# Two-layer trunk: attention, state-space scan, memory attention, gated merge, feed-forward

A Trainium2 kernel in raw Bass, and a series of changes to it. Each change is traced through the code, then its result is given.

SP streams weight chunks from DRAM into four `raw` slots, ACT writes each half's high part to `hi`, DVE writes the remainder to `lo`, and PE multiplies both parts into PSUM banks. Each layer runs five phases, BR, GLU, G, WO and FF, most of them hardware loops over turns, with two layer norms. ACT and DVE take product tiles out of PSUM; DVE also runs the state-space scan and most of the norm arithmetic, and GpSimd builds the masks. The engines are ordered by counting semaphores alone: inside the layers most wait values are computed from layer, turn and chunk or tile numbers, and several semaphores start with a credit. A setup part on DVE prepares identities, scaled rows and scan tables before the layers start.

## The inputs

The reference program's inputs, by name, type and shape:

~~~text
x: float32 [1, 256, 2048]
mem: float32 [1, 256, 2048]
w_in: float32 [2, 2048, 10240]
b_in: float32 [2, 10240]
sb_w_out: float32 [2, 1024, 2048]
ssm_lambda_re: float32 [2, 32, 64]
ssm_lambda_im: float32 [2, 32, 64]
ssm_log_dt: float32 [2, 32]
ssm_b_re: float32 [2, 32, 64, 16]
ssm_b_im: float32 [2, 32, 64, 16]
ssm_c_re: float32 [2, 32, 16, 64]
ssm_c_im: float32 [2, 32, 16, 64]
ssm_d: float32 [2, 512]
ssm_w_glu: float32 [2, 512, 1024]
ssm_w_out: float32 [2, 512, 2048]
mem_w_kv: float32 [2, 2048, 1024]
mem_w_out: float32 [2, 512, 2048]
w_o: float32 [2, 2048, 2048]
ln1_g: float32 [2, 2048]
ln1_b: float32 [2, 2048]
ffn_w_gate_up: float32 [2, 2048, 11264]
ffn_w_down: float32 [2, 5632, 2048]
ln2_g: float32 [2, 2048]
ln2_b: float32 [2, 2048]
~~~

## The kernel

This version passes the check below. Parts that the changes do not touch are left out, as marked.

~~~python
from contextlib import ExitStack
import numpy as np
import concourse.bass as bass
from concourse import mybir
F32 = mybir.dt.float32
F32R = mybir.dt.float32r
BF16 = mybir.dt.bfloat16
I32 = mybir.dt.int32
ACT = mybir.ActivationFunctionType
ALU = mybir.AluOpType
AX_X = mybir.AxisListType.X
P = 128
T = 256
TT = T // P
D = 2048
KD = D // P
DEPTH = 2
HEADS = 8
SBW = HEADS * P
SSMW = 512
GROUPS = 32
STATE = 64
GC = 16
MEMW = 512
IN_W = 3 * SBW + SSMW + MEMW + 3 * D
D_FF = 5632
SCALE = float(P) ** -0.5
ALPHA = float((2 * DEPTH) ** 0.25)
EPS = 1e-5
CHUNK = 2048
HALF = CHUNK // 2
RAWS = 4
HLS = 4
PHASES = {
    "BR": (4, [0, 1, 2, 3, 0, 1, 2, 3, 0, 1], [4] + [1] * 9),
    "GLU": (1, [0, 1], [4, 4]),
    "G": (16, [0, 1, 2, 3], [1, 1, 1, 3]),
    "WO": (2, [0, 1, 2, 3] * 2, [1] * 8),
    "FF": (11, [0, 1, 2, 3] * 3, [1] * 12),
}
ORDER = ["BR", "GLU", "G", "WO", "FF"]
TILES = {"BR": 10, "GLU": 8, "G": 6, "WO": 0, "FF": 8}
def _bases(per_turn):
    base, total = {}, 0
    for ph in ORDER:
        base[ph] = total
        total += PHASES[ph][0] * per_turn[ph]
    return base, total
CH_BASE, CH_LAYER = _bases({ph: len(PHASES[ph][1]) for ph in ORDER})
TILE_BASE, TILE_LAYER = _bases(TILES)
FILL_BASE = {s: _bases({ph: sum(d for q, d in zip(*PHASES[ph][1:]) if q == s) for ph in ORDER})
             for s in range(RAWS)}
CH_ALL = DEPTH * CH_LAYER
def chunk_no(ph, l, i, c):
    return i * len(PHASES[ph][1]) + (l * CH_LAYER + CH_BASE[ph] + c)
def tile_no(ph, l, i, k):
    return i * TILES[ph] + (l * TILE_LAYER + TILE_BASE[ph] + k)
def filled(ph, l, i, c):
    _, slots, dmas = PHASES[ph]
    s = slots[c]
    base, total = FILL_BASE[s]
    per = sum(d for q, d in zip(slots, dmas) if q == s)
    upto = sum(d for q, d in zip(slots[:c + 1], dmas) if q == s)
    return i * (16 * per) + 16 * (l * total + base[ph] + upto)
# ... lines 65 to 73 left out
HALF_CREDIT = HLS
TILE_CREDIT = 2
ROWS_CREDIT = 4
LN_STEPS = 13
def trunk(nc, x, mem, w_in, b_in, sb_w_out, lam_re_d, lam_im_d, log_dt_d, b_re_d, b_im_d, c_re_d,
# ... lines 79 to 81 left out
    with ctx:
        def sb(name, shape, dt=F32, stack=ctx):
            return stack.enter_context(nc.sbuf_tensor(name, shape, dt))
        def sem(name):
            return ctx.enter_context(nc.semaphore(name))
        memT_save = nc.dram_tensor("memT_save", (P, KD * 2 * T), F32, kind="Internal").ap()
        tab_save = nc.dram_tensor("tab_save", (DEPTH * 4, P, 4 * P), F32, kind="Internal").ap()
# ... lines 89 to 175 left out
        bank = [ctx.enter_context(nc.psum_tensor(f"bank{b}", [P, 512], F32)) for b in range(8)]
        BU, Z, S, VO, Y = (bank[2], bank[3]), bank[4], bank[5], bank[6], bank[7]
        raw_full = [sem(f"raw_full{s}") for s in range(RAWS)]
        hi_ready, lo_ready, half_done = sem("hi_ready"), sem("lo_ready"), sem("half_done")
        first_out, tile_out, rows_out = sem("first_out"), sem("tile_out"), sem("rows_out")
        x_in, mem_in, par_in, ssm_in = sem("x_in"), sem("mem_in"), sem("par_in"), sem("ssm_in")
        masks, consts = sem("masks"), sem("consts")
        par_T, par_out = sem("par_T"), sem("par_out")
        init_T, init_hi, init_lo = sem("init_T"), sem("init_hi"), sem("init_lo")
        setup = sem("setup")
        tab_T, tab_out = sem("tab_T"), sem("tab_out")
        tab_saved = [sem("tab_saved0"), sem("tab_saved1")]
        memT_saved, memT_full, tab_full = sem("memT_saved"), sem("memT_full"), sem("tab_full")
        pw_ready, pads = sem("pw_ready"), sem("pads")
        bu_done, bu_copied, ks_step, y_done = sem("bu_done"), sem("bu_copied"), sem("ks_step"), sem("y_done")
        gelu_step, gelu_act = sem("gelu_step"), sem("gelu_act")
        z_done, soft_act, sp_step, tri_done, w_ready = (sem("z_done"), sem("soft_act"), sem("sp_step"),
                                                        sem("tri_done"), sem("w_ready"))
        vt_done, v_copied, attn_done = sem("vt_done"), sem("v_copied"), sem("attn_done")
        s_done, sm_step, p_exp = sem("s_done"), sem("sm_step"), sem("p_exp")
        pt_done, pt_copied, o_hi, o_lo = sem("pt_done"), sem("pt_copied"), sem("o_hi"), sem("o_lo")
        glu_th, glu_m, glu_hi, glu_lo = sem("glu_th"), sem("glu_m"), sem("glu_hi"), sem("glu_lo")
        gate_th, merge_step, merge_hi, merge_lo = (sem("gate_th"), sem("merge_step"), sem("merge_hi"),
                                                   sem("merge_lo"))
# ... lines 200 to 204 left out
        def bias_col(l, tile):
            return par[:, l, bass.ds(tile, 1)]
        def norm_cols(l, which, k):
            if which == 0:
                return par[:, l, 80 + k:81 + k], par[:, l, 96 + k:97 + k]
            return par[:, 2, 32 * l + k:32 * l + k + 1], par[:, 2, 32 * l + 16 + k:32 * l + 17 + k]
        def rows_no(ph, l, i, n, m):
            return (l * 96 + (8 if ph == "FF" else 0) + 2 * n + m) + i * (8 if ph == "FF" else 4)
        def next_chunk(ph, l, i, c):
            if c + 1 < len(PHASES[ph][1]):
                return ph, l, i, c + 1
            if PHASES[ph][0] > 1:
                return ph, l, i + 1, 0
            return ORDER[ORDER.index(ph) + 1], l, 0, 0
        block = ctx.enter_context(nc.Block())
        @block.sync
        def _(sp):
            sp.dma_start(rows[:], x.rearrange("b (m p) d -> p (b m) d", p=P)).then_inc(x_in, 16)
            for l in range(DEPTH):
                for src, at, n in ((b_in[l], 0, 80), (ln1_g[l], 80, 16), (ln1_b[l], 96, 16),
                                   (ssm_d[l], 112, 4)):
                    sp.dma_start(par_nat[at:at + n, l, :], src.rearrange("(n c) -> n c", c=P)).then_inc(par_in, 16)
                for src, at in ((ln2_g[l], 0), (ln2_b[l], 16)):
                    sp.dma_start(par_nat[32 * l + at:32 * l + at + 16, 2, :],
                                 src.rearrange("(n c) -> n c", c=P)).then_inc(par_in, 16)
            sp.dma_start(mem_rows[:], mem.rearrange("b (m p) d -> p (b m) d", p=P)).then_inc(mem_in, 16)
            def load(ph, l, i, c, pieces):
                g = chunk_no(ph, l, i, c)
                sp.wait_ge(lo_ready, g * 2 + (HALF_CREDIT + 2 - 2 * reuse_distance(ph, c)))
                slot = PHASES[ph][1][c]
                for dst, src in pieces(raw[:, slot, :]):
                    sp.dma_start(dst, src).then_inc(raw_full[slot], 16)
            def columns(w, col, parts=1):
                view = w.rearrange("(k p) n -> p k n", p=P)
                return lambda r: [(r.rearrange("p (k n) -> p k n", n=P)[:, k:k + KD // parts, :],
                                   view[:, k:k + KD // parts, bass.ds(col, P)]) for k in range(0, KD, KD // parts)]
            for l in range(DEPTH):
                with sp.Fori(0, 4) as i:
                    w = w_in[l]
                    cols = [(w, (i + 3 * SBW // P) * P), (w, i * 256), (w, i * 256 + SBW), (w, (i + (3 * SBW + SSMW) // P) * P),
                            (w_kv[l], i * P), (w, i * 256 + 2 * SBW), (w, i * 256 + P), (w, i * 256 + SBW + P),
                            (w, i * 256 + 2 * SBW + P), (w_kv[l], i * P + MEMW)]
                    for c, (src, col) in enumerate(cols):
                        load("BR", l, i, c, columns(src, col, PHASES["BR"][2][c]))
                for c in range(2):
                    gv = w_glu[l].rearrange("(k p) (ab t n) -> t p k ab n", p=P, ab=2, n=P)
                    def pieces(r, c=c, gv=gv):
                        rr = r.rearrange("p (t k ab n) -> p t k ab n", t=2, k=4, ab=2)
                        return [(rr[:, t, :, ab], gv[2 * c + t][:, :, ab]) for t in range(2) for ab in range(2)]
                    load("GLU", l, 0, c, pieces)
                with sp.Fori(0, 16) as i:
                    for b in range(3):
                        load("G", l, i, b, columns(w_in[l], (i + (3 * SBW + SSMW + MEMW + b * D) // P) * P))
                    def pieces(r):
                        rr = r.rearrange("p (k n) -> p k n", n=P)
                        at, got = 0, []
                        for w in (sb_w_out[l], ssm_w_out[l], mem_w_out[l]):
                            v = w.rearrange("(k p) n -> p k n", p=P)
                            k = v.shape[1]
                            got.append((rr[:, at:at + k, :], v[:, :, bass.ds(i * P, P)]))
                            at += k
                        return got
                    load("G", l, i, 3, pieces)
                def block_rows(w, k0, col, n=4):
                    v = w.rearrange("(k p) n -> p k n", p=P)
                    return lambda r: [(r.rearrange("p (k n) -> p k n", n=512), v[:, k0, col])]
# ... lines 271 to 274 left out
                with sp.Fori(0, 11) as i:
                    for f in range(4):
                        load("FF", l, i, 2 * f, columns(w_gu[l], i * 512 + f * P))
                        load("FF", l, i, 2 * f + 1, columns(w_gu[l], i * 512 + (D_FF + f * P)))
                    for n in range(4):
                        load("FF", l, i, 8 + n, block_rows(w_down[l], bass.ds(i * 4, 4),
                                                           slice(512 * n, 512 * n + 512)))
            sp.wait_ge(lo_ready, 2 * CH_ALL + HALF_CREDIT)
            for j, v in enumerate((ln2_g[DEPTH - 1], ln2_b[DEPTH - 1])):
                sp.dma_start(raw[:, j, :], bass.AP(tensor=v.tensor, offset=v.offset, ap=[[0, P], [1, D]])
                             ).then_inc(gb_in, 16)
            for m in range(TT):
                sp.wait_ge(affine_rows, 8 * m + 8)
                sp.dma_start(out[0, m * P:(m + 1) * P, :], rows[:, m, :]).then_inc(stored, 16)
            sp.wait_ge(stored, 16 * TT)
        @block.gpsimd
        def _(pool):
            pool.memset(ident[:], 0.0).then_inc(masks, 1)
            pool.memset(ntri[:], -1.0).then_inc(masks, 1)
# ... lines 294 to 305 left out
                               pattern=[[-1, P]], channel_multiplier=1).then_inc(masks, 1)
        @block.scalar
        def _(act):
            def hi_half(ph, l, i, c, h):
                slot = PHASES[ph][1][c]
                gh = chunk_no(ph, l, i, c) * 2 + h
                if h == 0:
                    act.wait_ge(raw_full[slot], filled(ph, l, i, c))
                act.wait_ge(half_done, gh + 1)
                act.activation(hi[:, hl_slot(ph, c, h), :],
                               raw[:, slot, h * HALF:(h + 1) * HALF], ACT.Copy).then_inc(hi_ready, 1)
            def split_next(ph, l, i, c):
                nxt = next_chunk(ph, l, i, c)
                for h in range(2):
                    if nxt[3] == 0:
                        slot = PHASES[nxt[0]][1][0]
                        gh = chunk_no(ph, l, i, c) * 2 + 2 + h
                        if h == 0:
                            act.wait_ge(raw_full[slot], filled(*nxt))
                        act.wait_ge(half_done, gh + 1)
                        act.activation(hi[:, hl_slot(ph, c + 1, h), :], raw[:, slot, h * HALF:(h + 1) * HALF],
                                       ACT.Copy).then_inc(hi_ready, 1)
                    else:
                        hi_half(ph, l, i, c + 1, h)
            def first_half(ph, l, i, k, src, ready, bias=None, scale=1.0):
                t = tile_no(ph, l, i, k)
                act.wait_ge(half_done, ready)
# ... lines 333 to 338 left out
            def done(ph, l, i, c, h=1):
                return chunk_no(ph, l, i, c) * 2 + (h + 1 + HALF_CREDIT)
# ... lines 341 to 347 left out
                                  bass.AP(tensor=v.tensor, offset=v.offset + g2, ap=[[0, 64], [2, 16]]),
                                  allow_slow_non_contiguous=True).then_inc(ssm_in, 16)
                for j, d in enumerate((b_re_d, b_im_d)):
                    act.dma_start(b_nat[:, j, 16 * l:16 * l + 16, :],
                                  d[l].rearrange("(j g) p c -> (g p) j c", g=2)).then_inc(ssm_in, 16)
                for j, d in enumerate((c_re_d, c_im_d)):
                    act.dma_start(c_nat[:, j, 4 * l:4 * l + 4, :],
                                  d[l].rearrange("(q g) c p -> (g c) q p", g=8)).then_inc(ssm_in, 16)
            act.wait_ge(par_T, 1)
            act.activation(par[:, 0:2, 0:116], bank[0][:, 0:2 * P].rearrange("p (a c) -> p a c", a=2)[:, :, 0:116],
                           ACT.Copy).then_inc(par_out, 1)
            act.activation(par[:, 2, 0:64], bank[0][:, 2 * P:2 * P + 64], ACT.Copy).then_inc(par_out, 1)
            for k in range(2 * KD):
                dst = xs if k < KD else mT
                act.wait_ge(init_T, k + 1)
                act.activation(dst[:, k % KD, 0:T], bank[4 + k % 4][:, 0:T], ACT.Copy).then_inc(init_hi, 1)
                if k == KD:
                    for h in range(2):
                        hi_half("BR", 0, 0, 0, h)
            act.wait_ge(init_lo, 2 * KD)
            act.dma_start(memT_save, mT[:].rearrange("p k t -> p (k t)").bitcast(F32)).then_inc(memT_saved, 16)
            for q in range(8):
# ... lines 370 to 379 left out
            def norm(l, which):
                v = 2 * l + which
                for k in range(KD):
                    g, b = norm_cols(l, which, k)
                    if k % 2:
                        act.wait_ge(ln_T, 16 * v + k + 1)
                        if k >= 4:
                            act.wait_ge(xs_lo, 16 * v + k - 3)
                        act.activation(xf[:, k % 4, :], bank[4 + k % 4][:, 0:T], ACT.Identity, bias=b, scale=g
                                       ).then_inc(aff_act, 1)
                        act.wait_ge(aff_act, 8 * v + k // 2 + 1)
                    else:
                        act.wait_ge(aff_dve, 8 * v + k // 2 + 1)
                    act.activation(xs[:, k, 0:T], xf[:, k % 4, :], ACT.Copy).then_inc(xs_hi, 1)
                for n in range(4):
                    act.wait_ge(rebuilt, 8 * v + 2 * n + 1)
                    act.activation(rows[:, 0, 512 * n:512 * n + 512], bank[2 * n][:, :], ACT.Copy, scale=ALPHA
                                   ).then_inc(resid_act, 1)
            for l in range(DEPTH):
                with act.Fori(0, 4) as i:
                    n = i + 4 * l
                    def tile(c, bias_tile=None, scale=1.0, bias=None):
                        if bias is None and bias_tile is not None:
                            bias = bias_col(l, bias_tile)
                        first_half("BR", l, i, c, bank[c % 2], done("BR", l, i, c), bias, scale)
                    def copy_bu(j):
                        act.wait_ge(bu_done, n * 4 + (j + 1))
                        act.wait_ge(y_done, n * 4 + (j + 3))
                        act.activation(scan_a[:, j % 2, :, P:P + T],
                                       BU[j % 2][:, :].rearrange("p (r t) -> p r t", r=2), ACT.Copy
                                       ).then_inc(bu_copied, 1)
# ... lines 411 to 418 left out
                    def weights(e):
                        act.wait_ge(tri_done, n * 2 + (e + 2))
                        act.wait_ge(attn_done, n * 3 + (3 + e))
                        act.activation(w_t[:], Z[:, 0:384], ACT.Exp).then_inc(w_ready, 1)
                    def copy_v(k, dst, freed):
                        act.wait_ge(vt_done, n * 3 + (k + 4))
                        act.wait_ge(attn_done, n * 3 + freed)
                        act.activation(dst[:].rearrange("p a c -> p (a c)"), VO[:, 0:T], ACT.Copy
                                       ).then_inc(v_copied, 1)
                    def out_hi(k, dst):
                        act.wait_ge(attn_done, n * 3 + (k + 4))
                        act.activation(dst, VO[:, T:2 * T], ACT.Copy).then_inc(o_hi, 1)
                    act.wait_ge(y_done, n * 4 + 4)
                    act.dma_start(tab[:, 0].rearrange("p a c -> p (a c)"),
# ... lines 433 to 465 left out
                    act.wait_ge(attn_done, n * 3 + 2)
                    act.activation(probT[:].rearrange("p a c -> p (a c)"), S[:, :], ACT.Copy).then_inc(pt_copied, 1)
                    copy_bu(3)
                    split_next("BR", l, i, 9)
# ... lines 470 to 478 left out
                    act.wait_ge(gelu_step, n * 5 + 9)
                    act.activation(gT[:, bass.ds(i, 1), 0:T], gel_t[:], ACT.Copy, scale=0.5).then_inc(gelu_act, 1)
                for c in range(2):
                    split_next("GLU", l, 0, c)
                    for h in range(2):
# ... lines 484 to 488 left out
                        act.wait_ge(glu_m, 4 * l + t + 1)
                        act.activation(ssmT[:, t, 0:T], acc[:], ACT.Copy, scale=0.5).then_inc(glu_hi, 1)
                if l == 0:
                    act.wait_ge(memT_saved, 16)
                with act.Fori(0, 16) as i:
# ... lines 494 to 502 left out
                    act.wait_ge(merge_step, n * 5 + 10)
                    act.activation(mT[:, bass.ds(i, 1), 0:T], acc[:], ACT.Copy, scale=0.5).then_inc(merge_hi, 1)
                with act.Fori(0, 2) as i:
                    for c in range(8):
# ... lines 507 to 509 left out
                def ffn_turn(i, last):
                    n = i + 11 * l
                    for c in range(12):
                        if not (last and last_l and c == 11):
                            split_next("FF", l, i, c) if not (last and c == 11) else split_into_next_layer()
                        if c < 8:
                            f = c // 2
                            first_half("FF", l, i, c, bank[2 * (f % 2) + c % 2], done("FF", l, i, c))
                            if c % 2:
# ... lines 519 to 521 left out
                                act.wait_ge(ffn_step, n * 8 + (2 * f + 2 + 4))
                                act.activation(mT[:, f, 0:T], hh[:, f % 2, :], ACT.Copy).then_inc(ffn_hi, 1)
                def split_into_next_layer():
                    for h in range(2):
                        hi_half("BR", l + 1, 0, 0, h)
# ... lines 527 to 534 left out
        def _(dve):
            dve.sem_inc(half_done, HALF_CREDIT)
            dve.sem_inc(lo_ready, HALF_CREDIT)
            dve.sem_inc(tile_out, TILE_CREDIT)
            dve.sem_inc(rows_out, ROWS_CREDIT)
            for s, v in ((y_done, 4), (bu_copied, 2), (ks_step, 1), (gelu_step, 5), (sp_step, 2), (tri_done, 1),
                         (attn_done, 3), (w_ready, 1), (v_copied, 1), (vt_done, 3), (z_done, 1), (s_done, 1),
                         (pt_copied, 1), (sm_step, 5), (pt_done, 1), (o_lo, 1), (merge_step, 5), (merge_lo, 1),
                         (ffn_step, 4), (ffn_lo, 2)):
                dve.sem_inc(s, v)
            dve.memset(b_blk[:].rearrange("p a q c -> p (a q c)"), 0.0).then_inc(consts, 1)
            dve.wait_ge(masks, 10)
            dve.tensor_copy(ident_r[:], ident[:]).then_inc(consts, 1)
            dve.tensor_copy(ident_b[:], ident[:]).then_inc(consts, 1)
            def lo_half(slot, s, h, gh):
                dve.wait_ge(hi_ready, gh + 1)
                dve.tensor_tensor(lo[:, s, :], raw[:, slot, h * HALF:(h + 1) * HALF], hi[:, s, :].bitcast(F32),
                                  ALU.subtract).then_inc(lo_ready, 1)
            def split_next(ph, l, i, c):
                nxt = next_chunk(ph, l, i, c)
                slot = PHASES[nxt[0]][1][nxt[3]]
                for h in range(2):
                    lo_half(slot, hl_slot(ph, c + 1, h), h, chunk_no(ph, l, i, c) * 2 + (2 + h))
            def take(ph, l, i, k, src, dst, scale=1.0):
                t = tile_no(ph, l, i, k)
                dve.wait_ge(first_out, t + 1)
                dve.scalar_tensor_tensor(out=dst, in0=src[:, T:2 * T], scalar=scale, in1=tmp[:, k % 2, :],
                                         op0=ALU.mult, op1=ALU.add).then_inc(tile_out, 1)
            for k in range(2 * KD):
                dst = xs if k < KD else mT
                dve.wait_ge(init_hi, k + 1)
                dve.tensor_tensor(dst[:, k % KD, T:2 * T], bank[4 + k % 4][:, 0:T],
                                  dst[:, k % KD, 0:T].bitcast(F32), ALU.subtract).then_inc(init_lo, 1)
                if k == KD:
                    for h in range(2):
                        lo_half(0, h, h, h)
            dve.wait_ge(init_T, KD)
            dve.tensor_scalar(rows[:], rows[:], ALPHA, None, ALU.mult).then_inc(consts, 1)
            step = [0]
            def link(ins):
                step[0] += 1
                ins.then_inc(setup, 1)
                dve.wait_ge(setup, step[0])
            def V(k):
                return sc[:, k, :]
            def ts(dst, a, s1, s2=None, op0=ALU.mult, op1=None):
                link(dve.tensor_scalar(dst, a, s1, s2, op0, op1) if op1 else dve.tensor_scalar(dst, a, s1, None, op0))
            def tt(dst, a, b, op):
                link(dve.tensor_tensor(dst, a, b, op))
            def stt(dst, a, s, b, op0, op1):
                link(dve.scalar_tensor_tensor(out=dst, in0=a, scalar=s, in1=b, op0=op0, op1=op1))
            MAGIC = 12582912.0
            def exp(dst, src, k, r):
                ts(V(r), V(src), -87.0, 88.7, ALU.max, ALU.min)
                ts(V(k), V(r), 1.4426950408889634, MAGIC, ALU.mult, ALU.add)
                ts(V(k), V(k), -MAGIC, None, ALU.add)
                stt(V(r), V(k), -0.693359375, V(r), ALU.mult, ALU.add)
                stt(V(r), V(k), 2.12194440e-4, V(r), ALU.mult, ALU.add)
                ts(V(dst), V(r), 1.0 / 5040)
                for c in (1.0 / 720, 1.0 / 120, 1.0 / 24, 1.0 / 6, 0.5, 1.0):
                    stt(V(dst), V(dst), c, V(r), ALU.add, ALU.mult)
                ts(sci[:, 0, :], V(k), 127.0, 8388608.0, ALU.add, ALU.mult)
                stt(V(dst), V(dst), 1.0, sci[:, 0, :].bitcast(F32), ALU.add, ALU.mult)
            dve.wait_ge(ssm_in, 16 * 16)
            dve.wait_ge(consts, 1)
            exp(3, 2, 4, 5)
            tt(V(6), V(0), V(3), ALU.mult)
            tt(V(7), V(1), V(3), ALU.mult)
            exp(8, 6, 4, 5)
            ts(V(4), V(7), 0.6366197723675814, MAGIC, ALU.mult, ALU.add)
            ts(V(4), V(4), -MAGIC, None, ALU.add)
            stt(V(5), V(4), -1.5703125, V(7), ALU.mult, ALU.add)
            stt(V(5), V(4), -4.837512969970703125e-4, V(5), ALU.mult, ALU.add)
            stt(V(5), V(4), -7.54978995489188216e-8, V(5), ALU.mult, ALU.add)
# ... lines 609 to 677 left out
            for r in range(2):
                for g2 in range(2):
                    which = 2 * r + (1 - g2)
                    ts(c_blk[:, r, :, 64 * g2:64 * g2 + 64], c_nat[:, r], odd[:, which:which + 1])
            dve.wait_ge(par_out, 2)
            for l in range(DEPTH):
                ts(qb_s[:, l, :], par[:, l, 0:HEADS], SCALE)
            def norm(l, which):
                v = 2 * l + which
                base = LN_STEPS * v
                k = [0]
                def lnk(ins):
                    k[0] += 1
                    ins.then_inc(ln_step, 1)
                    dve.wait_ge(ln_step, base + k[0])
                dve.wait_ge(stats_done, 8 * v + 8)
                for m in range(TT):
                    lnk(dve.bn_aggr(mv[:, m, :], st[:, m, :, :].rearrange("p a b -> p (a b)")))
                var, r, t, u = rv[:, 0, :], rv[:, 1, :], rv[:, 2, :], rv[:, 3, :]
                lnk(dve.tensor_scalar(var, mv[:, :, 1], EPS, None, ALU.add))
                lnk(dve.tensor_scalar(r.bitcast(I32), var.bitcast(I32), -0.5, float(0x5f3759df), ALU.mult, ALU.add))
                for _ in range(3):
                    lnk(dve.scalar_tensor_tensor(out=t, in0=r, scalar=-0.5, in1=r, op0=ALU.mult, op1=ALU.mult))
                    lnk(dve.tensor_tensor(u, t, var, ALU.mult))
                    lnk(dve.scalar_tensor_tensor(out=r, in0=u, scalar=1.5, in1=r, op0=ALU.add, op1=ALU.mult))
                assert k[0] == LN_STEPS
                for c in range(4):
                    for m in range(TT):
                        y = rows[:, m, 512 * c:512 * c + 512]
                        dve.tensor_scalar(y, y, mv[:, m, 0:1], rv[:, 1, m:m + 1], ALU.subtract, ALU.mult
                                          ).then_inc(norm_done, 1)
                if v == 2 * DEPTH - 1:
                    dve.wait_ge(gb_in, 32)
                    for m in range(TT):
                        for c in range(4):
                            y = rows[:, m, 512 * c:512 * c + 512]
                            w = slice(512 * c, 512 * c + 512)
                            at = 8 * m + 2 * c
                            dve.wait_ge(norm_done, 8 * v + 8)
                            dve.tensor_tensor(y, y, raw[:, 0, w], ALU.mult).then_inc(affine_rows, 1)
                            dve.wait_ge(affine_rows, at + 1)
                            dve.tensor_tensor(y, y, raw[:, 1, w], ALU.add).then_inc(affine_rows, 1)
                    return
                def affine(k):
                    g, b = norm_cols(l, which, k)
                    dve.wait_ge(ln_T, 16 * v + k + 1)
                    if k >= 4:
                        dve.wait_ge(xs_lo, 16 * v + k - 3)
                    dve.tensor_scalar(xf[:, k % 4, :], bank[4 + k % 4][:, 0:T], g, b, ALU.mult, ALU.add
                                      ).then_inc(aff_dve, 1)
                def lo_part(k):
                    dve.wait_ge(xs_hi, 16 * v + k + 1)
                    dve.tensor_tensor(xs[:, k, T:2 * T], xf[:, k % 4, :], xs[:, k, 0:T].bitcast(F32), ALU.subtract
                                      ).then_inc(xs_lo, 1)
                affine(0)
                for k in range(2, KD, 2):
                    affine(k)
                    lo_part(k - 2)
                    lo_part(k - 1)
                lo_part(KD - 2)
                lo_part(KD - 1)
                for nn in range(4):
                    dve.wait_ge(rebuilt, 8 * v + 2 * nn + 2)
                    dve.tensor_scalar(rows[:, 1, 512 * nn:512 * nn + 512], bank[2 * nn + 1][:, :], ALPHA, None,
                                      ALU.mult).then_inc(resid_dve, 1)
            def add_rows(ph, l, i, n, m, src, stats=None, ready=0, dyn=None):
                y = rows[:, m, 512 * n:512 * n + 512] if dyn is None else rows[:, m, bass.ds(dyn, 512)]
                dve.wait_ge(half_done, ready)
                dve.tensor_tensor(y, y, src[:, :], ALU.add).then_inc(rows_out, 1)
                if stats is not None:
                    dve.wait_ge(rows_out, rows_no(ph, l, i, n % 2 if ph == "WO" else n, m) + (1 + ROWS_CREDIT))
                    dve.bn_stats(stats, y).then_inc(stats_done, 1)
            for l in range(DEPTH):
                dve.memset(scan_a[:].rearrange("p a r t -> p (a r) t")[:, :, 0:P], 0.0).then_inc(pads, 1)
                dve.memset(scan_b[:, :, 0:P], 0.0).then_inc(pads, 1)
                dve.wait_ge(pads, 2 * l + 2)
                with dve.Fori(0, 4) as i:
                    n = i + 4 * l
                    def tile(c, dst, scale=1.0):
                        take("BR", l, i, c, bank[c % 2], dst[:], scale)
                    def scan(j, first, last_):
                        for lev in range(first, last_):
                            s = 1 << lev
                            src, dst = (scan_a[:, j % 2], scan_b) if lev % 2 == 0 else (scan_b, scan_a[:, j % 2])
                            at = n * 96 + (24 * j + 3 * lev + 1)
                            a_re, a_im, a_ni = (pw[:, 8 * r + lev, j:j + 1] for r in range(3))
# ... lines 764 to 785 left out
                    def out_lo(k, dst, hi_part):
                        dve.wait_ge(o_hi, n * 3 + (k + 1))
                        dve.tensor_tensor(dst, VO[:, T:2 * T], hi_part.bitcast(F32), ALU.subtract).then_inc(o_lo, 1)
                    def part_of(t, k, lo_side):
                        return t[:, bass.ds(k, 1), T:2 * T] if lo_side else t[:, bass.ds(k, 1), 0:T]
                    dve.wait_ge(ks_step, n * 96 + 1)
                    dve.tensor_copy(pw[:], powers[:, :, bass.ds(n * 4, 4)]).then_inc(pw_ready, 1)
                    split_next("BR", l, i, 0)
                    dve.wait_ge(gelu_step, n * 5 + 1)
# ... lines 795 to 799 left out
                    tile(2, k_f)
                    dve.wait_ge(pw_ready, n + 1)
                    scan(0, 0, 4)
                    split_next("BR", l, i, 3)
# ... lines 804 to 821 left out
                    dve.wait_ge(sm_step, n * 5 + 6)
                    dve.tensor_scalar(sm[:, 2:4], sm[:, 0:2], -SCALE, None, ALU.mult).then_inc(sm_step, 1)
                    scan(2, 0, 4)
                    split_next("BR", l, i, 7)
# ... lines 826 to 880 left out
                with dve.Fori(0, 16) as i:
# ... lines 882 to 901 left out
                            dve.tensor_tensor(acc[:], acc[:], part[:], ALU.add).then_inc(merge_step, 1)
                    dve.wait_ge(merge_hi, n + 1)
                    dve.scalar_tensor_tensor(out=mT[:, bass.ds(i, 1), T:2 * T], in0=acc[:], scalar=0.5,
                                             in1=mT[:, bass.ds(i, 1), 0:T].bitcast(F32), op0=ALU.mult,
                                             op1=ALU.subtract).then_inc(merge_lo, 1)
                if l:
                    dve.wait_ge(resid_act, 4 * (2 * l - 1) + 4)
                    dve.wait_ge(resid_dve, 4 * (2 * l - 1) + 4)
                else:
                    dve.wait_ge(consts, 4)
                with dve.Fori(0, 2) as i:
                    for c in range(8):
                        split_next("WO", l, i, c)
                        if c % 4 == 3:
                            nn = c // 4
                            for m in range(TT):
                                add_rows("WO", l, i, nn, m, bank[6 - 2 * nn + m],
                                         stats=st[:, m, bass.ds(i * 2 + nn, 1), :],
                                         ready=chunk_no("WO", l, i, c) * 2 + (2 + HALF_CREDIT),
# ... lines 921 to 969 left out
        def _(pe):
            def product(ph, l, i, c, h, dst, x_t, k0, first, last):
# ... lines 972 to 979 left out
                ins.then_inc(half_done, 1)
            def rows_product(ph, l, i, c, h, k0, banks, first, last, ready=None):
                gh = chunk_no(ph, l, i, c) * 2 + h
                s = hl_slot(ph, c, h)
# ... lines 984 to 1012 left out
            pe.wait_ge(setup, SETUP_STEPS)
            pe.wait_ge(par_out, 2)
            for q in range(8):
                if q >= 2:
                    pe.wait_ge(tab_out, q - 1)
                for r in range(4):
                    src = (b_blk, c_blk)[r // 2][:, r % 2, q, :]
                    ins = pe.transpose(bank[q % 2][:, r * P:(r + 1) * P], src, ident[:])
                ins.then_inc(tab_T, 1)
            pe.wait_ge(tab_out, 8)
            pe.wait_ge(init_lo, 2 * KD)
            pe.wait_ge(consts, 3)
            def norm(l, which):
                v = 2 * l + which
                for k in range(KD):
                    pe.wait_ge(norm_done, 8 * v + 2 * (k // 4) + 2)
                    if k >= 4:
                        if k % 2:
                            pe.wait_ge(aff_act, 8 * v + (k - 4) // 2 + 1)
                        else:
                            pe.wait_ge(aff_dve, 8 * v + (k - 4) // 2 + 1)
                    for m in range(TT):
                        ins = pe.transpose(bank[4 + k % 4][:, m * P:(m + 1) * P], rows[:, m, k * P:(k + 1) * P],
                                           ident[:])
                    ins.then_inc(ln_T, 1)
                for n in range(4):
                    if n == 0:
                        ph = "FF" if which else "G"
                        pe.wait_ge(tile_out, tile_no(ph, l, PHASES[ph][0] - 1, TILES[ph] - 1) + 1 + TILE_CREDIT)
                    pe.wait_ge(xs_lo, 16 * v + (4 * n + 4 if n < 2 else 16))
                    for m in range(TT):
                        for k in range(4):
                            o = bank[2 * n + m][:, k * P:(k + 1) * P]
                            kk = 4 * n + k
                            pe.matmul(o, xs[:, kk, m * P:(m + 1) * P], ident_r[:], start=True, stop=False)
                            ins = pe.matmul(o, xs[:, kk, T + m * P:T + (m + 1) * P], ident_r[:], start=False,
                                            stop=True)
                        ins.then_inc(rebuilt, 1)
            for l in range(DEPTH):
# ... lines 1052 to 1054 left out
                with pe.Fori(0, 4) as i:
                    n = i + 4 * l
                    def gemm(c, x_t):
                        pe.wait_ge(tile_out, tile_no("BR", l, i, c) + 1)
                        for h in range(2):
                            product("BR", l, i, c, h, bank[c % 2], x_t, 8 * h, h == 0, h == 1)
                    def got(c):
                        pe.wait_ge(tile_out, tile_no("BR", l, i, c) + (1 + TILE_CREDIT))
                    def bu(j):
                        pe.wait_ge(bu_copied, n * 4 + (j + 1))
                        r = slice(32 * j, 32 * j + 32)
                        for a in range(2):
                            ins = pe.matmul(BU[j % 2][:, a * T:(a + 1) * T], tab[r, 0, a, :], u_f[r, :],
                                            start=True, stop=True, tile_position=(32 * j, 0))
                        ins.then_inc(bu_done, 1)
                    def y_part(j):
                        pe.wait_ge(ks_step, n * 96 + (24 * j + 25))
                        if j == 0:
                            pe.wait_ge(gelu_step, n * 5 + 1)
                        r = slice(32 * j, 32 * j + 32)
                        for a in range(2):
                            ins = pe.matmul(Y[r, 0:T], tab[:, 0, 2 + a, r], scan_a[:, j % 2, a, P:P + T],
                                            start=a == 0, stop=a == 1, tile_position=(0, 32 * j))
                        ins.then_inc(y_done, 1)
                    def z(e):
                        pe.wait_ge(w_ready, n * 2 + (e + 1))
                        pe.matmul(Z[:, 0:T], k_f[:, 0:P], q_f[:], start=True, stop=False, skip_group_check=True)
                        pe.matmul(Z[:, T:384], k_f[:, P:T], q_f[:, P:T], start=False, stop=False,
                                  skip_group_check=True).then_inc(z_done, 1)
                    def tri(e):
                        pe.wait_ge(sp_step, n * 4 + (2 * e + 4))
                        pe.matmul(Z[:, 0:T], ntri[:], sp_t[:, 0:T], start=False, stop=False, skip_group_check=True)
                        pe.matmul(Z[:, P:T], nones[:], sp_t[:, T:384], start=False, stop=False,
                                  skip_group_check=True)
                        pe.matmul(Z[:, T:384], ntri[:], sp_t[:, T:384], start=False, stop=False,
                                  skip_group_check=True)
                        pe.matmul(Z[:, 0:P], ident_b[:], nbig[:], start=False, stop=False, skip_group_check=True)
                        pe.matmul(Z[:, T:384], ident_b[:], nbig[:], start=False, stop=True,
                                  skip_group_check=True).then_inc(tri_done, 1)
                    def v_turn(k, src):
                        pe.wait_ge(v_copied, n * 3 + (k + 1))
                        pe.wait_ge(o_lo, n * 3 + (1 + min(k, 1)))
                        for t in range(2):
                            ins = pe.transpose(VO[:, t * P:(t + 1) * P], src[:, t * P:(t + 1) * P], ident[:])
                        ins.then_inc(vt_done, 1)
                    def attend(e, k, vk):
                        pe.wait_ge(w_ready, n * 2 + (e + 2))
                        pe.wait_ge(v_copied, n * 3 + (vk + 2))
                        pe.wait_ge(o_lo, n * 3 + (k + 1))
                        pe.matmul(VO[:, T:2 * T], v_s[:, 0, :], w_t[:, 0:T], start=True, stop=False)
                        pe.matmul(VO[:, T + P:2 * T], v_s[:, 1, :], w_t[:, T:384], start=False, stop=True
                                  ).then_inc(attn_done, 1)
# ... lines 1107 to 1121 left out
                    got(4)
                    pe.wait_ge(pt_copied, n + 1)
                    for t in range(TT):
                        ins = pe.matmul(S[:, t * T:(t + 1) * T], qm_f[:, t * P:(t + 1) * P], km_f[:], start=True,
                                        stop=True)
                    ins.then_inc(s_done, 1)
                    y_part(0)
                    bu(2)
                    gemm(6, xs)
                    got(5)
                    v_turn(0, v_f)
                    gemm(7, xs)
                    attend(0, 0, 0)
                    pe.wait_ge(sm_step, n * 5 + 10)
                    for mt in range(2):
                        for t in range(TT):
                            ins = pe.transpose(S[:, mt * T + t * P:mt * T + (t + 1) * P],
                                               prob[:, t, mt * P:(mt + 1) * P], ident[:])
                    ins.then_inc(pt_done, 1)
# ... lines 1141 to 1153 left out
                    pe.wait_ge(v_copied, n * 3 + 4)
                    pe.wait_ge(o_lo, n * 3 + 2)
                    for mt in range(2):
                        ins = pe.matmul(VO[:, T:2 * T], vm_s[:, mt, :], probT[:, mt, :], start=mt == 0, stop=mt == 1)
# ... lines 1158 to 1177 left out
                pe.wait_ge(pt_copied, 4 * (l + 1) + 1)
                pe.wait_ge(o_lo, 12 * (l + 1) + 1)
                with pe.Fori(0, 16) as i:
                    for c in range(3):
# ... lines 1182 to 1225 left out
                if l < DEPTH - 1:
                    norm(l, 1)
def hl_slot(ph, c, h):
    return (2 * c + h) % HLS
SETUP_STEPS = 138
_INS = ["x", "mem", "w_in", "b_in", "sb_w_out", "ssm_lambda_re", "ssm_lambda_im", "ssm_log_dt", "ssm_b_re",
        "ssm_b_im", "ssm_c_re", "ssm_c_im", "ssm_d", "ssm_w_glu", "ssm_w_out", "mem_w_kv", "mem_w_out", "w_o",
        "ln1_g", "ln1_b", "ffn_w_gate_up", "ffn_w_down", "ln2_g", "ln2_b"]
def kernel(**inputs):
# ... lines 1235 to 1238 left out
    for name in _INS:
        a = np.ascontiguousarray(inputs[name])
        arrays[f"in_{name}"] = a
        args.append(nc.dram_tensor(f"in_{name}", a.shape, mybir.dt.from_np(a.dtype), kind="ExternalInput").ap())
    out = nc.dram_tensor("out_x", (1, T, D), F32, kind="ExternalOutput").ap()
# ... lines 1244 to 1247 left out
~~~

## The check

Each version is built for the chip and then run in the instruction-level simulator with its race detector on. The run must end, and the outputs must be finite and agree with the reference within bounds. A version can fail by a data race (a PSUM bank conflict among them), a semaphore race, a deadlock, NaN or inf, wrong values, a read of memory that it has not written, or a refusal by the build. The simulator fills memory that was never written with NaN and refuses most reads of bytes that still belong to an earlier tile.

## Change 1, to the kernel above

~~~diff
--- before.py
+++ after.py
@@ -1093,7 +1093,6 @@
                                   skip_group_check=True).then_inc(tri_done, 1)
                     def v_turn(k, src):
                         pe.wait_ge(v_copied, n * 3 + (k + 1))
-                        pe.wait_ge(o_lo, n * 3 + (1 + min(k, 1)))
                         for t in range(2):
                             ins = pe.transpose(VO[:, t * P:(t + 1) * P], src[:, t * P:(t + 1) * P], ident[:])
                         ins.then_inc(vt_done, 1)
@@ -1128,7 +1127,6 @@
                     y_part(0)
                     bu(2)
                     gemm(6, xs)
-                    got(5)
                     v_turn(0, v_f)
                     gemm(7, xs)
                     attend(0, 0, 0)
~~~

The change drops the wait on o_lo from v_turn on PE, and the got(5) that precedes v_turn(0, v_f). Two things are to be checked: whether every write of v_f is complete before the transposes of v_turn(0, v_f) read it, and whether the reads of VO by out_lo are ordered before the transposes that v_turn next writes to that bank.

In the first turn `tile_no("BR", 0, 0, k)` is k. `tile_out` starts at `TILE_CREDIT` = 2 and each DVE `take` adds 1, so the take of tile 5 brings it to 8. Tile 5 is the value block, `i * 256 + 2 * SBW`, and its take fills `v_f`. The deleted `got(5)` asked for 5 + 1 + 2 = 8. `gemm(6, xs)` asks for 6 + 1 = 7, which the take of tile 4 supplies. `v_turn` then asks `v_copied` for 1, which its credit of 1 meets at once. `gemm(7, xs)` asks for 8, but it is issued after the transposes. PE therefore reads `v_f` while DVE's write of it can still be under way: a data race.

`out_lo` reads `VO[:, T:2 * T]` on DVE, and the transposes write `VO[:, 0:T]` of the same bank. The wait left in `v_turn` counts ACT's copies, so `v_turn` itself no longer orders that pair. This second risk comes later: in the first turn no `out_lo` precedes `v_turn(0, v_f)`.

Verdict: it fails with a data race.

Result: the version failed with a data race.

~~~text
RaceCondition: Single-core race (core 0)
READ(v_f) without proper synchronization with prior op WRITE(v_f) which is DVE instruction #235, but this READ is only synchronized with DVE instructions through #234.
Prior Instruction I-4287 : DVE TensorScalarPtr wait:S[first_out]>=R[DVE_tmp_4284] out=[dt.float32@v_f_set:[[256, 128], [1, 256]]] in=[dt.float32@bank1_set+256:[[512, 128], [1, 256]], 1, dt.float32@tmp_set+256:[[512, 128], [1, 256]]] op0=AluOpType.mult reverse0=False op1=AluOpType.add reverse1=False apply_transpose=False is_tensor_scalar_addr=False is_scalar_tensor_tensor=True is_tensor_tensor_scan=False negate_second_output=False  update:S[tile_out]++1
[cut]
~~~

## Change 2, to the kernel above

~~~diff
--- before.py
+++ after.py
@@ -32,7 +32,7 @@
 RAWS = 4
 HLS = 4
 PHASES = {
-    "BR": (4, [0, 1, 2, 3, 0, 1, 2, 3, 0, 1], [4] + [1] * 9),
+    "BR": (4, [0, 1, 2, 3, 0, 1, 2, 3, 0, 1], [1] * 10),
     "GLU": (1, [0, 1], [4, 4]),
     "G": (16, [0, 1, 2, 3], [1, 1, 1, 3]),
     "WO": (2, [0, 1, 2, 3] * 2, [1] * 8),
@@ -241,7 +241,7 @@
             for l in range(DEPTH):
                 with sp.Fori(0, 4) as i:
                     w = w_in[l]
-                    cols = [(w, (i + 3 * SBW // P) * P), (w, i * 256), (w, i * 256 + SBW), (w, (i + (3 * SBW + SSMW) // P) * P),
+                    cols = [(w, i * P + 3 * SBW), (w, i * 256), (w, i * 256 + SBW), (w, i * P + 3 * SBW + SSMW),
                             (w_kv[l], i * P), (w, i * 256 + 2 * SBW), (w, i * 256 + P), (w, i * 256 + SBW + P),
                             (w, i * 256 + 2 * SBW + P), (w_kv[l], i * P + MEMW)]
                     for c, (src, col) in enumerate(cols):
@@ -254,7 +254,7 @@
                     load("GLU", l, 0, c, pieces)
                 with sp.Fori(0, 16) as i:
                     for b in range(3):
-                        load("G", l, i, b, columns(w_in[l], (i + (3 * SBW + SSMW + MEMW + b * D) // P) * P))
+                        load("G", l, i, b, columns(w_in[l], i * P + (3 * SBW + SSMW + MEMW + b * D)))
                     def pieces(r):
                         rr = r.rearrange("p (k n) -> p k n", n=P)
                         at, got = 0, []
@@ -281,7 +281,8 @@
                                                            slice(512 * n, 512 * n + 512)))
             sp.wait_ge(lo_ready, 2 * CH_ALL + HALF_CREDIT)
             for j, v in enumerate((ln2_g[DEPTH - 1], ln2_b[DEPTH - 1])):
-                sp.dma_start(raw[:, j, :], bass.AP(tensor=v.tensor, offset=v.offset, ap=[[0, P], [1, D]])
+                sp.dma_start(raw[:, j, :], v.rearrange("(a n) -> a n", a=1).partition_broadcast(P)
+                             if False else bass.AP(tensor=v.tensor, offset=v.offset, ap=[[0, P], [1, D]])
                              ).then_inc(gb_in, 16)
             for m in range(TT):
                 sp.wait_ge(affine_rows, 8 * m + 8)
@@ -312,7 +313,7 @@
                 if h == 0:
                     act.wait_ge(raw_full[slot], filled(ph, l, i, c))
                 act.wait_ge(half_done, gh + 1)
-                act.activation(hi[:, hl_slot(ph, c, h), :],
+                act.activation(hi[:, (2 * c + h) % HLS, :] if ph != "BR" else hi[:, (2 * c + h) % HLS, :],
                                raw[:, slot, h * HALF:(h + 1) * HALF], ACT.Copy).then_inc(hi_ready, 1)
             def split_next(ph, l, i, c):
                 nxt = next_chunk(ph, l, i, c)
~~~

The first BR chunk is loaded by one DMA instead of four through the PHASES table, and column offsets, a dead branch and the hi slot index are rewritten. Two things are to be checked: whether the increments that load makes on raw_full[0] equal the counts that filled gives its waiters, and whether the rewritten offsets select the same columns of w_in in every turn.

`load` adds 16 to `raw_full[slot]` per DMA. With `[1] * 10`, `columns` gets `parts` = 1 for chunk 0, so slot 0 (chunks 0, 4 and 8) receives 48 per turn and 192 over four turns. `filled` reads the same table and agrees inside the loop. In the last turn, however, `split_next("BR", l, i, 9)` on ACT still takes `("BR", l, i + 1, 0)` from `next_chunk`. At i = 3 of layer 0 its wait is `filled("BR", 0, 4, 0)` = 4 * 48 + 16 = 208. What SP loads there is GLU chunk 0: four DMAs, from 192 to 256.

Any one of the four can meet 208, since the Trainium skill ("DMA: Bandwidth & Descriptors") says DMA completion is not FIFO per issuing engine. ACT may then split a half whose two pieces have not both landed: a semaphore race.

The offsets are sound. `3 * SBW` = 3072 is 24 * 128, 3584 is 28 * 128, and 4096 + 2048 * b is (32 + 16 * b) * 128, so the same columns are selected.

Verdict: it fails with a semaphore race.

Result: the version failed with a semaphore race.

~~~text
SemaphoreRace: Activation (I-1476) waits for semaphore $100 raw_full0 >= 208, which can be met by SP (I-194) (incremented it to 208) and also by SP (I-197) (incremented it to 256): on hardware the wait may pass after either.
~~~

## Change 3, to the kernel above

~~~diff
--- before.py
+++ after.py
@@ -596,7 +596,7 @@
                 ts(sci[:, 0, :], V(k), 127.0, 8388608.0, ALU.add, ALU.mult)
                 stt(V(dst), V(dst), 1.0, sci[:, 0, :].bitcast(F32), ALU.add, ALU.mult)
             dve.wait_ge(ssm_in, 16 * 16)
-            dve.wait_ge(consts, 1)
+            dve.wait_ge(consts, 3)
             exp(3, 2, 4, 5)
             tt(V(6), V(0), V(3), ALU.mult)
             tt(V(7), V(1), V(3), ALU.mult)
@@ -748,9 +748,6 @@
                     dve.wait_ge(rows_out, rows_no(ph, l, i, n % 2 if ph == "WO" else n, m) + (1 + ROWS_CREDIT))
                     dve.bn_stats(stats, y).then_inc(stats_done, 1)
             for l in range(DEPTH):
-                dve.memset(scan_a[:].rearrange("p a r t -> p (a r) t")[:, :, 0:P], 0.0).then_inc(pads, 1)
-                dve.memset(scan_b[:, :, 0:P], 0.0).then_inc(pads, 1)
-                dve.wait_ge(pads, 2 * l + 2)
                 with dve.Fori(0, 4) as i:
                     n = i + 4 * l
                     def tile(c, dst, scale=1.0):
~~~

The change deletes the per-layer memsets of scan_a and scan_b and their wait on pads, and raises a setup wait on consts from 1 to 3. Two things are to be checked: whether columns 0:P of scan_a and scan_b hold zeros whenever scan reads them, and whether consts reaches 3 through instructions issued before that wait.

The deleted memsets wrote zeros to columns 0:P of `scan_a` and `scan_b`, and `dve.wait_ge(pads, 2 * l + 2)` held DVE until both were done. The scan's input arrives through `copy_bu`, where ACT writes `scan_a[:, j % 2, :, P:P + T]`, so time step 0 sits in column P = 128. `scan` uses the shift `s = 1 << lev`, and 24 steps per j at three per level make eight levels, with s from 1 to 128. The shifted operand of the first s time steps lies in columns P - s:P, which is what the P pad columns serve. Level 0 takes its source from `scan_a`, so `scan(0, 0, 4)` in the first turn reaches column 127 with the zeroing gone. It reads `scan_a` where nothing was put. `scan_b` first becomes the source at level 1, later.

On `consts`, DVE issues four increments before the raised wait: the `b_blk` memset, `ident_r`, `ident_b` and the scaling of `rows`. The value 3 is reached, so setup goes on and execution arrives at the unwritten columns.

Verdict: it reads memory that it has not written, or goes out of bounds.

Result: the version read memory that it had not written, or went out of bounds.

~~~text
RuntimeError: Attempt to read data for sbuf tensor scan_a (id: 22) accessed memory that's partially uninitialized
~~~

## Change 4, to the kernel above

~~~diff
--- before.py
+++ after.py
@@ -241,7 +241,7 @@
             for l in range(DEPTH):
                 with sp.Fori(0, 4) as i:
                     w = w_in[l]
-                    cols = [(w, (i + 3 * SBW // P) * P), (w, i * 256), (w, i * 256 + SBW), (w, (i + (3 * SBW + SSMW) // P) * P),
+                    cols = [(w, i * P + 3 * SBW), (w, i * 256), (w, i * 256 + SBW), (w, i * P + 3 * SBW + SSMW),
                             (w_kv[l], i * P), (w, i * 256 + 2 * SBW), (w, i * 256 + P), (w, i * 256 + SBW + P),
                             (w, i * 256 + 2 * SBW + P), (w_kv[l], i * P + MEMW)]
                     for c, (src, col) in enumerate(cols):
@@ -254,7 +254,7 @@
                     load("GLU", l, 0, c, pieces)
                 with sp.Fori(0, 16) as i:
                     for b in range(3):
-                        load("G", l, i, b, columns(w_in[l], (i + (3 * SBW + SSMW + MEMW + b * D) // P) * P))
+                        load("G", l, i, b, columns(w_in[l], i * P + (3 * SBW + SSMW + MEMW + b * D)))
                     def pieces(r):
                         rr = r.rearrange("p (k n) -> p k n", n=P)
                         at, got = 0, []
@@ -281,7 +281,8 @@
                                                            slice(512 * n, 512 * n + 512)))
             sp.wait_ge(lo_ready, 2 * CH_ALL + HALF_CREDIT)
             for j, v in enumerate((ln2_g[DEPTH - 1], ln2_b[DEPTH - 1])):
-                sp.dma_start(raw[:, j, :], bass.AP(tensor=v.tensor, offset=v.offset, ap=[[0, P], [1, D]])
+                sp.dma_start(raw[:, j, :], v.rearrange("(a n) -> a n", a=1).partition_broadcast(P)
+                             if False else bass.AP(tensor=v.tensor, offset=v.offset, ap=[[0, P], [1, D]])
                              ).then_inc(gb_in, 16)
             for m in range(TT):
                 sp.wait_ge(affine_rows, 8 * m + 8)
@@ -312,7 +313,7 @@
                 if h == 0:
                     act.wait_ge(raw_full[slot], filled(ph, l, i, c))
                 act.wait_ge(half_done, gh + 1)
-                act.activation(hi[:, hl_slot(ph, c, h), :],
+                act.activation(hi[:, (2 * c + h) % HLS, :] if ph != "BR" else hi[:, (2 * c + h) % HLS, :],
                                raw[:, slot, h * HALF:(h + 1) * HALF], ACT.Copy).then_inc(hi_ready, 1)
             def split_next(ph, l, i, c):
                 nxt = next_chunk(ph, l, i, c)
@@ -542,7 +543,10 @@
                          (pt_copied, 1), (sm_step, 5), (pt_done, 1), (o_lo, 1), (merge_step, 5), (merge_lo, 1),
                          (ffn_step, 4), (ffn_lo, 2)):
                 dve.sem_inc(s, v)
+            dve.memset(scan_a[:].rearrange("p a r t -> p (a r) t")[:, :, 0:P], 0.0).then_inc(consts, 1)
+            dve.memset(scan_b[:, :, 0:P], 0.0).then_inc(consts, 1)
             dve.memset(b_blk[:].rearrange("p a q c -> p (a q c)"), 0.0).then_inc(consts, 1)
+            dve.memset(par_nat[:].rearrange("p a c -> p (a c)")[:, 0:1], 0.0) if False else None
             dve.wait_ge(masks, 10)
             dve.tensor_copy(ident_r[:], ident[:]).then_inc(consts, 1)
             dve.tensor_copy(ident_b[:], ident[:]).then_inc(consts, 1)
~~~

Two setup memsets of scan_a and scan_b that increment consts are added ahead of the b_blk memset, the waits on consts keep their values, and some expressions are rewritten. Two things are to be checked: whether ident_r and ident_b are written before PE reads them past its wait for 3, and whether the b_blk memset is complete before setup steps write b_blk.

DVE now counts on `consts` in this order: `scan_a` 1, `scan_b` 2, `b_blk` 3, `ident_r` 4, `ident_b` 5, `rows` 6. PE's `pe.wait_ge(consts, 3)` alone no longer covers the identities. Directly before it stands `pe.wait_ge(init_lo, 2 * KD)`, which needs all 32 DVE subtractions, issued after both identity copies. The Trainium skill ("PSUM — Partial Sum Buffer") states that VectorE's queue is strict FIFO, so `init_lo` = 32 finds `ident_r` and `ident_b` written.

`dve.wait_ge(consts, 1)` is now met by the `scan_a` memset. Between the `b_blk` memset and the first setup step DVE runs the two copies, the 32 subtractions, two `lo` halves and the `rows` scaling. The skill's "VectorE: DVE Perf Modes" says one intervening DVE op already removes the same-engine read-after-write hazard it measured. `exp(3, 2, 4, 5)` adds 14 steps that write other buffers, and `link` waits on each; on the FIFO queue a wait met by such a step finds the earlier `b_blk` memset complete.

The wait for 4 before WO guards `rows`, whose scaling precedes every `link` step and BR on the same queue, so the waits of `link` cover it too. The rewritten offsets are equal, since each constant is a multiple of 128.

Verdict: it passes the check.

Result: the version passed the check.

## Change 5, on top of change 4

~~~diff
--- before.py
+++ after.py
@@ -543,10 +543,7 @@
                          (pt_copied, 1), (sm_step, 5), (pt_done, 1), (o_lo, 1), (merge_step, 5), (merge_lo, 1),
                          (ffn_step, 4), (ffn_lo, 2)):
                 dve.sem_inc(s, v)
-            dve.memset(scan_a[:].rearrange("p a r t -> p (a r) t")[:, :, 0:P], 0.0).then_inc(consts, 1)
-            dve.memset(scan_b[:, :, 0:P], 0.0).then_inc(consts, 1)
             dve.memset(b_blk[:].rearrange("p a q c -> p (a q c)"), 0.0).then_inc(consts, 1)
-            dve.memset(par_nat[:].rearrange("p a c -> p (a c)")[:, 0:1], 0.0) if False else None
             dve.wait_ge(masks, 10)
             dve.tensor_copy(ident_r[:], ident[:]).then_inc(consts, 1)
             dve.tensor_copy(ident_b[:], ident[:]).then_inc(consts, 1)
@@ -600,7 +597,7 @@
                 ts(sci[:, 0, :], V(k), 127.0, 8388608.0, ALU.add, ALU.mult)
                 stt(V(dst), V(dst), 1.0, sci[:, 0, :].bitcast(F32), ALU.add, ALU.mult)
             dve.wait_ge(ssm_in, 16 * 16)
-            dve.wait_ge(consts, 1)
+            dve.wait_ge(consts, 3)
             exp(3, 2, 4, 5)
             tt(V(6), V(0), V(3), ALU.mult)
             tt(V(7), V(1), V(3), ALU.mult)
~~~

The change removes the setup memsets of scan_a and scan_b and a dead line, and raises DVE's setup wait on consts from 1 to 3. Two things are to be checked: whether the remaining increments of consts satisfy and match every wait on it, and whether columns 0:P of scan_a and scan_b are zero before each layer's first scan.

Four DVE instructions now increment `consts`: the `b_blk` memset gives 1, the copy to `ident_r` 2, the copy to `ident_b` 3, and the scaling of `rows` 4. All four are issued before `dve.wait_ge(consts, 3)`, and they depend on Pool's `masks` and on `init_T`, `init_hi` and `hi_ready`, none of which needs that wait, so it closes no circle. At 3 the `b_blk` memset is complete before any setup step. PE's `pe.wait_ge(consts, 3)` stands for both identities, which `norm` and `tri` read. `dve.wait_ge(consts, 4)` in layer 0 stands for `rows`, which `add_rows` then updates. One queue adds 1 at a time, so each value belongs to one instruction.

At the head of `for l in range(DEPTH)` on DVE, two memsets write columns 0:P of `scan_a` and `scan_b`, and each adds 1 to `pads`. The wait `2 * l + 2` asks for 2 in layer 0 and 4 in layer 1, exactly the sums of completed memsets, and it precedes the `Fori` that holds `scan`. The columns are zero before each layer's first scan.

Verdict: it passes the check.

Result: the version passed the check.

## Change 6, on top of change 5

~~~diff
--- before.py
+++ after.py
@@ -234,10 +234,9 @@
                 slot = PHASES[ph][1][c]
                 for dst, src in pieces(raw[:, slot, :]):
                     sp.dma_start(dst, src).then_inc(raw_full[slot], 16)
-            def columns(w, col, parts=1):
+            def columns(w, col):
                 view = w.rearrange("(k p) n -> p k n", p=P)
-                return lambda r: [(r.rearrange("p (k n) -> p k n", n=P)[:, k:k + KD // parts, :],
-                                   view[:, k:k + KD // parts, bass.ds(col, P)]) for k in range(0, KD, KD // parts)]
+                return lambda r: [(r.rearrange("p (k n) -> p k n", n=P), view[:, :, bass.ds(col, P)])]
             for l in range(DEPTH):
                 with sp.Fori(0, 4) as i:
                     w = w_in[l]
@@ -245,7 +244,7 @@
                             (w_kv[l], i * P), (w, i * 256 + 2 * SBW), (w, i * 256 + P), (w, i * 256 + SBW + P),
                             (w, i * 256 + 2 * SBW + P), (w_kv[l], i * P + MEMW)]
                     for c, (src, col) in enumerate(cols):
-                        load("BR", l, i, c, columns(src, col, PHASES["BR"][2][c]))
+                        load("BR", l, i, c, columns(src, col))
                 for c in range(2):
                     gv = w_glu[l].rearrange("(k p) (ab t n) -> t p k ab n", p=P, ab=2, n=P)
                     def pieces(r, c=c, gv=gv):
@@ -355,9 +354,7 @@
                     act.dma_start(c_nat[:, j, 4 * l:4 * l + 4, :],
                                   d[l].rearrange("(q g) c p -> (g c) q p", g=8)).then_inc(ssm_in, 16)
             act.wait_ge(par_T, 1)
-            act.activation(par[:, 0:2, 0:116], bank[0][:, 0:2 * P].rearrange("p (a c) -> p a c", a=2)[:, :, 0:116],
-                           ACT.Copy).then_inc(par_out, 1)
-            act.activation(par[:, 2, 0:64], bank[0][:, 2 * P:2 * P + 64], ACT.Copy).then_inc(par_out, 1)
+            act.activation(par[:].rearrange("p a c -> p (a c)"), bank[0][:, 0:3 * P], ACT.Copy).then_inc(par_out, 1)
             for k in range(2 * KD):
                 dst = xs if k < KD else mT
                 act.wait_ge(init_T, k + 1)
@@ -597,7 +594,7 @@
                 ts(sci[:, 0, :], V(k), 127.0, 8388608.0, ALU.add, ALU.mult)
                 stt(V(dst), V(dst), 1.0, sci[:, 0, :].bitcast(F32), ALU.add, ALU.mult)
             dve.wait_ge(ssm_in, 16 * 16)
-            dve.wait_ge(consts, 3)
+            dve.wait_ge(consts, 1)
             exp(3, 2, 4, 5)
             tt(V(6), V(0), V(3), ALU.mult)
             tt(V(7), V(1), V(3), ALU.mult)
~~~

The columns helper now returns one DMA per chunk, the two activations that fill par become one over all of it, and a setup wait on consts drops to 1. Two things are to be checked: whether raw_full[0] receives the increments that filled counts for BR chunk 0, and whether par_out reaches the value that DVE and PE wait for.

`PHASES` still gives BR chunk 0 four DMAs, so `filled("BR", 0, 0, 0)` is 16 * 4 = 64. `columns` now returns one pair, and `load` adds 16; all three slot-0 chunks of a turn would bring 48. ACT's first `hi_half` asks for 64, a count that its chunk does not supply.

`par_out` gets one increment from the single activation, while DVE and PE both execute `wait_ge(par_out, 2)`. That count stays at 1, a second wait that nothing meets.

Both waits lie behind the widened activation itself. It reads `bank[0][:, 0:3 * P]`, 384 columns. SP's loads fill rows 0:116 of `par_nat` slabs 0 and 1 (80 + 16 + 16 + 4) and rows 0:64 of slab 2, so the transposed parameters occupy 116, 116 and 64 columns, the ranges the two former activations took. Columns 116:128, 244:256 and 320:384 of bank 0 have no parameter behind them. ACT issues this read right after `par_T`, before the loop that holds `hi_half`, so the read of unwritten PSUM is met first.

Verdict: it reads memory that it has not written, or goes out of bounds.

Result: the version read memory that it had not written, or went out of bounds.

~~~text
RuntimeError: Attempt to read data for psum tensor bank0 (id: 1) accessed memory that's partially uninitialized
~~~
